# A change to a kernel

A Trainium2 kernel in raw Bass. Each change is traced through the code before it is run; then its result is given, and at the end why.

## The inputs

From the reference program:

~~~python
D_MODEL = 1024
BATCH = 1
SEQ = 512
DEPTH = 1
D_MIX = D_MODEL
C_CONV = D_MIX // 2
C_POOL = D_MIX - C_CONV
CONV_HEADS = 8
CONV_WIDTH = 31
POOL_WINDOWS = (2, 4, 8, 16)
N_POOL_GROUPS = len(POOL_WINDOWS)
POOL_GROUP = C_POOL // N_POOL_GROUPS
D_IN = 2 * C_CONV + C_POOL
D_FF = ((8 * D_MODEL // 3 + 255) // 256) * 256
RMS_EPS = 1e-6
LN_EPS = 1e-5
DEPTH_2 = 2
CHUNK = 64
Q_BLOCK = 128
N_A_LAYERS = DEPTH_2 // 2
N_B_LAYERS = DEPTH_2 - N_A_LAYERS
HEAD_DIM = 64
FOX_HEADS = D_MODEL // HEAD_DIM
DIFF_HEADS = D_MODEL // (2 * HEAD_DIM)
DIFF_V_DIM = 2 * HEAD_DIM
D_FF_2 = 2816
CONV_WIDTH_2 = 3
ROPE_THETA = 10000.0
RMS_EPS_2 = 1e-5
DN_ALPHA = (2 * DEPTH_2) ** 0.25
DN_BETA = (8 * DEPTH_2) ** -0.25
_drawn_inputs = setup_inputs
def setup_inputs(seed=0):
    out = dict(first_inputs(seed))
    for name, value in second_inputs(seed + 1).items():
        if name != "x":
            out[name + "_2"] = value
    return out
def setup_inputs(seed=0):
    import zlib
    import numpy as np
    out = dict(_drawn_inputs(seed))
    spreads = {}
    factors = {'b_in': 5.846, 'ln_b': 5.491, 'b_subln_g_2': 8.0, 'ffn_conv_b_2': 6.331}
    for name, (base, spread) in spreads.items():
        noise = np.random.default_rng([zlib.crc32(name.encode()), seed]).standard_normal(out[name].shape)
        drawn = base * np.exp(spread * noise) if base else spread * noise
        out[name] = __import__('jax').numpy.asarray(drawn.astype(out[name].dtype))
    for name, factor in factors.items():
        out[name] = (out[name] * factor).astype(out[name].dtype)
    return out
~~~

## The kernel

This version passes the check below. Parts that the changes do not touch are left out, as marked.

~~~python
from contextlib import ExitStack, contextmanager
import numpy as np
import concourse.bass as bass
from concourse import mybir
P = 128
S = 512
D = 1024
DT = D // P
QT = S // P
C_CONV = 512
CT = C_CONV // P
TAPS = 31
WINDOWS = (2, 4, 8, 16)
PAD = 16
D_FF = 2816
FT = D_FF // P
HEAD = 64
FOX_HEADS = D // HEAD
CHUNK = 64
KEYS = S - P
RMS_EPS, LN_EPS, SUB_EPS = 1e-6, 1e-5, 1e-5
ALPHA = 4.0 ** 0.25
LAMBDA_INIT = 0.8 - 0.6 * float(np.exp(-0.3))
MASKED = -1.0e30
UNITS = DT
UNIT = (8, 8, 4, 4)
LN_EXP_SET = 6
DOWN = (6, 6, 5, 5)
assert sum(DOWN) == FT
F32 = mybir.dt.float32
F32R = mybir.dt.float32r
BF16 = mybir.dt.bfloat16
ALU = mybir.AluOpType
ACT = mybir.ActivationFunctionType
AX_X = mybir.AxisListType.X
OPEN = 1
RAW = 2
SLOTS = 4
HALF = S // 2
LAST_DOWN = (3, 3, 8, 8)
assert sum(LAST_DOWN) == FT
STAGES = {}
_item, _turn = 0, DT
for _name, _n, _t in (("in", 12, 12), ("out", 8, 8), ("gu0", 2 * FT, 2 * FT), ("down0", 8 * len(DOWN), 8),
                      ("qkv1", 4 * UNITS, 4 * UNITS), ("out1", 8, 8), ("gu1", 2 * FT, 2 * FT),
                      ("down1", 8 * len(DOWN), 8), ("qkv2", 4 * UNITS, 4 * UNITS), ("out2", 8, 8),
                      ("gu2", 2 * FT, 2 * FT), ("down2", 8 * len(DOWN), 8)):
    STAGES[_name] = (_item, _turn)
    _item, _turn = _item + _n, _turn + _t
# ... lines 50 to 57 stand in the diff
NORMS = ["x", "conv", "out", "down0", "out1", "down1", "out2", "down2"]
NORM = [0, 2, 3, 4, 5, 6, 7]
CENTRED = [NORMS.index(x) for x in ("conv", "out1", "down1", "out2", "down2")]
WIDEN_AT = 1
TILES_OF_HALF = ((0, 1), (1, 1), (2, 2), (4, 2), (6, 2))
ENDS = ["out", "down0", "out1", "down1", "out2", "down2"]
TAIL = {x: (6, 7) if x[0] == "o" else (7,) for x in ENDS}
TAIL_BASE = {x: sum(len(TAIL[y]) for y in ENDS[:i]) for i, x in enumerate(ENDS)}
SUM_BASE = {x: OPEN + sum(DT - len(TAIL[y]) for y in ENDS[:i]) for i, x in enumerate(ENDS)}
def stat(n, h=0):
    return n + 1 if n < 2 else 2 * n - 1 + h
def centred_stat(n, h=0):
    i = CENTRED.index(n)
    return 1 if i == 0 else 2 * i + h
def half_tile(m, h, t):
    return 2 * DT * (m - 1) + DT * h + t
def centred_tile(m, h, t):
    return 2 * DT * (m - 3) + DT * h + t
ROWS0 = {}
_row = 0
for _name, _n in (("g_mix", 8), ("b_in", 12), ("b_dw", 4), ("ln_g", 4), ("ln_b", 4), ("s_pool", 4),
                  ("g_ffn", 8), ("g_final", 8), ("ln_attn_g_2", 16), ("ln_attn_b_2", 16),
                  ("ln_ffn_g_2", 16), ("ln_ffn_b_2", 16), ("b_subln_g_2", 1)):
    ROWS0[_name] = (_row, _n)
    _row += _n
ROWS_OF = [_row, TAPS * CT, 2 * 44, 2 * 44, 2 * 44, 2 * 44]
class Nth:
    def __init__(self, base, it=0, per=0):
        if isinstance(it, int):
            base, it, per = base + it * per, 0, 0
        self.base, self.it, self.per = base, it, per
    def __add__(self, k):
        return Nth(self.base + k, self.it, self.per)
    def times(self, m, k=0):
        return Nth(self.base * m + k, self.it, self.per * m)
    def n(self, k=0):
        return self.base + k if isinstance(self.it, int) else self.it * self.per + (self.base + k)
    def slot(self, size):
        assert self.per % size == 0
        return self.base % size
    def round(self, size, k=0):
        if isinstance(self.it, int):
            return self.base // size + k
        assert self.per % size == 0
        return self.it * (self.per // size) + (self.base // size + k)
class Chain:
    def __init__(self, eng, sem):
        self.eng, self.sem, self.count, self.it, self.per = eng, sem, 0, None, 0
    def did(self, ins):
        ins.then_inc(self.sem, 1)
        self.count += 1
    def sync(self, but=0):
        if self.it is None:
            self.eng.wait_ge(self.sem, self.count - but)
        else:
            self.eng.wait_ge(self.sem, self.it * self.per + self.count)
    def link(self, ins):
        self.did(ins)
        self.sync()
    @contextmanager
    def loop(self, times, per, first=0):
        start = self.count
# ... lines 120 to 124 left out
def two_blocks(nc, A, out):
    ctx = ExitStack()
    with ctx:
# ... lines 128 to 289 left out
        s_done = sems("s_done", 2)
# ... lines 291 to 319 left out
        a_in, a_out = cols(A["a_w_in_2"][0]), cols(A["a_w_out_2"][0])
# ... lines 321 to 323 left out
        def down_part(i):
            t, j = divmod(i, 4)
# ... lines 326 to 345 left out
        def last_unit(u):
            return isinstance(u.it, int) and u.base == UNITS - 1
        def weave_units(Fori, part, apart=0):
            part(Nth(0), None)
            part(Nth(1), Nth(0))
            with Fori(0, (UNITS - 2) // 2 - apart) as it:
                for j in range(2):
                    part(Nth(2 + j, it, 2), Nth(1 + j, it, 2))
            for u in range(UNITS - 2 * apart, UNITS):
                part(Nth(u), Nth(u - 1))
            part(None, Nth(UNITS - 1))
        block = ctx.enter_context(nc.Block())
        @block.sync
        def _(sp):
            def load(g, src, kt=DT):
                if not (isinstance(g.it, int) and g.base < RAW):
                    sp.wait_ge(w_lo, g.times(2).n(2 * (1 - RAW)))
                sp.dma_start(raw[:, g.slot(RAW), 0:kt, 0:src.shape[2]], src).then_inc(w_landed[g.slot(RAW)], 16)
            def stage(name, times, per, source):
                with sp.Fori(0, times) as it:
                    for j in range(per):
                        load(Nth(STAGES[name][0] + j, it, per), *source(it, j))
            xv = A["x"][0].rearrange("(q p) d -> p q d", p=P)
            for q in range(QT):
                sp.dma_start(xin[:, q, :], xv[:, q, :]).then_inc(x_in[q], 16)
            def load_in(n):
                kind, c = IN_ORDER[n]
                c += {"gate": CT, "value": 0, "pool": 2 * CT}[kind]
                if n == 2:
                    sp.wait_ge(w_lo, 4)
                load(Nth(n), w_in[:, :, c * P:(c + 1) * P])
            def rows(i, r, src, signal):
                n = src.shape[0]
                sp.dma_start(prow[r:r + n, i, :], src).then_inc(signal, 16)
            load_in(0)
            load_in(1)
            for name, (r, n) in ROWS0.items():
                if name == "g_mix":
                    continue
                src = A[name]
                if len(src.shape) == 1:
                    src = src.rearrange("(t p) -> t p", p=P)
                else:
                    src = src.rearrange("l (t p) -> (l t) p", p=P)
                rows(0, r, src, rows0_in)
            load_in(2)
            load_in(3)
            rows(1, 0, A["w_dw"][0].rearrange("j (c p) -> (j c) p", p=P), par_in)
            for layer in range(2):
                taps = A["ffn_conv_w_2"][layer].rearrange("j (c p) -> j c p", p=P)
                rows(2 + 2 * layer, 0, taps[0], par_in)
                rows(2 + 2 * layer, 44, taps[1], par_in)
                rows(3 + 2 * layer, 0, taps[2], par_in)
                rows(3 + 2 * layer, 44, A["ffn_conv_b_2"][layer].rearrange("(c p) -> c p", p=P), par_in)
            sp.dma_start(wpool[:, :, :], A["w_pool"][0].rearrange("i g h -> g i h")).then_inc(small_in, 16)
            for n in range(4, 12):
                load_in(n)
            def tiles(w, first=0):
                def source(it, j):
                    return (w[:, :, bass.ds(it * 4 * P + (first + j) * P, P)],)
                return source
            def pairs(wa, wb, first_b=0):
                def source(it, j):
                    return ((wa, wb)[j % 2][:, :, bass.ds(it * 2 * P + (j // 2 + (first_b if j % 2 else 0)) * P, P)],)
                return source
            def down(name, w):
                def source(it, j):
                    k0, kt = down_part(j)
                    return (w[:, k0:k0 + kt, bass.ds(it * 2 * P + j // 4 * P, P)], kt)
                stage(name, DT // 2 - 1, 8, source)
                for i in range(4 * (DT - 2), 4 * DT):
                    k0, kt = down_part(i)
                    load(Nth(STAGES[name][0] + i), w[:, k0:k0 + kt, i // 4 * P:(i // 4 + 1) * P], kt)
            stage("out", 2, 4, tiles(w_out0))
            stage("gu0", FT // 2, 4, pairs(w_gate, w_up))
            down("down0", downs[0])
            def pack_q(u):
                turn = STAGES["qkv1"][1] + 4 * u
                if u == 0:
                    sp.wait_ge(bias_ones, 1)
                sp.wait_ge(bank_read[0], turn // 2 + 1)
                for e in range(2):
                    r = slice(HEAD * e, HEAD * e + HEAD)
                    sp.dma_start(QX[0:HEAD, u % 2, e, :].bitcast(F32), part_h[0][r, :].bitcast(F32)).then_inc(q_packed, 16)
                    sp.dma_start(QX[HEAD:P, u % 2, e, :].bitcast(F32), part_l[0][r, :].bitcast(F32)).then_inc(q_packed, 16)
# ... lines 431 to 450 stand in the diff
                        sp.dma_start(KB[HEAD + lo:HEAD + lo + 1, e, :].bitcast(F32), CC[h:h + 1, :].bitcast(F32)).then_inc(k_packed, 16)
            def fox_load(u, j):
                g = Nth(STAGES["qkv1"][0] + 4 * u + j)
                c = j if j < 2 else 2
                src = a_in[:, :, c * D + u * P:c * D + (u + 1) * P]
                if j < 2:
                    load(g, src)
                else:
                    load(g, src[:, 4 * (j - 2):4 * (j - 1), :], 4)
            def load_gates():
                sp.wait_ge(item_done, STAGES["qkv1"][0])
                sp.dma_start(wf[:, :, :], a_in[:, :, 3 * D:3 * D + FOX_HEADS]).then_inc(wf_in, 16)
                sp.dma_start(small[0:FOX_HEADS, 48:49], A["a_b_f_2"].rearrange("o h -> h o")).then_inc(wf_in, 16)
            for n in range(4 * UNITS + 8):
                u, j = divmod(n - 4, 4)
                if n == 4:
                    load_gates()
                if n == 4 or n == 5:
# ... lines 469 to 485 stand in the diff
                sp.wait_ge(w_lo, g.times(2).n(2 * (1 - RAW)))
                sp.dma_start(raw[:, g.slot(RAW), :, 0:HEAD], lower).then_inc(first_map[g.slot(RAW)], 16)
                sp.dma_start(raw[:, g.slot(RAW), :, HEAD:P], upper).then_inc(w_landed[g.slot(RAW)], 16)
            def diff_load(u, j):
                g = Nth(STAGES["qkv2"][0] + 4 * u + j)
                if j < 2:
                    w = (b_q, kv_w[:, :, 0:D])[j]
                    halves_in(g, w[:, :, u * HEAD:(u + 1) * HEAD], w[:, :, D // 2 + u * HEAD:D // 2 + (u + 1) * HEAD])
                else:
                    load(g, kv_w[:, 4 * (j - 2):4 * (j - 1), D + u * P:D + (u + 1) * P], 4)
            def pad_q(u):
                if u == 0:
                    sp.wait_ge(zeros_ready, 2)
                else:
                    for c in range(2):
                        sp.wait_ge(s_done[c], 4 * (UNITS + u))
                slot, lo_count = u % 2, 2 * u + 1
                for z, x, ready, count in ((QHZ, QKH, qk_hi, 2 * UNITS + lo_count), (QLZ, QKL, qk_lo, lo_count + OPEN)):
                    sp.wait_ge(ready, count)
                    for c in range(2):
                        for r in rows_of_map(c):
                            sp.dma_start(z[r, c, :].bitcast(F32), x[r, slot, 0, :].bitcast(F32)).then_inc(q_padded, 16)
            def load_rope():
                sp.wait_ge(item_done, STAGES["qkv2"][0])
                sp.dma_start(rope[:, 0, :], A["rope"][0]).then_inc(rope_in, 16)
                for b in range(4):
                    r = 0 if b >= 2 else 32
                    sp.dma_start(rope[32 * b:32 * b + 32, 1, :], A["rope"][1][r:r + 32, :]).then_inc(rope_in, 16)
                sp.dma_start(lamr[:, :], A["b_lambda_2"].rearrange("o a d -> o (a d)")).then_inc(rope_in, 16)
            for n in range(4 * UNITS + 8):
# ... lines 516 to 529 stand in the diff
            for n in range(2 * QT):
                q, half = divmod(n, 2)
                sp.wait_ge(*y_ready(n))
                sp.dma_start(ov[:, q, half * S:(half + 1) * S], yout[:, n, :]).then_inc(y_out, 16)
            sp.wait_ge(y_out, 16 * 2 * QT)
        @block.gpsimd
        def _(pool):
            own = Chain(pool, gv)
            def low(g, kt=DT, turned=False, of=range(2), count=1):
                s = g.slot(SLOTS)
                for half in of:
                    ks = halves(kt)[half]
                    wl, x, wh = WL[:, s, ks, :], raw[:, g.slot(RAW), ks, :], WH[:, s, ks, :].bitcast(F32)
                    if turned:
                        wl, x, wh = (maps_of_half(WL[:, s], half), half_of_maps(raw[:, g.slot(RAW)], half),
                                     maps_of_half(WH[:, s].bitcast(F32), half))
                    pool.wait_ge(w_hi, g.times(2).n(half + 1) if len(of) == 2 else count)
                    pool.tensor_tensor(wl, x, wh, ALU.subtract).then_inc(w_lo, 1)
            pool.memset(ident[:, :], 0.0).then_inc(consts, 1)
            pool.memset(ones[:, :], 1.0).then_inc(consts, 1)
            pool.wait_ge(consts, 1)
            pool.affine_select(out=identr[:, :], in_=ident[:, :], compare_op=ALU.not_equal, fill=1.0,
                               base=0, pattern=[[-1, P]], channel_multiplier=1).then_inc(consts, 1)
            for c in range(CT):
                pool.memset(ppad[:, c, 0:PAD], 0.0).then_inc(consts, 1)
                pool.memset(upad[:, c, 0:TAPS - 1], 0.0).then_inc(consts, 1)
            for c in range(2):
                pool.memset(psums[:, c, 0:PAD], 0.0).then_inc(consts, 1)
            for c in range(PAD):
                pool.memset(cnts[:, c:c + 1], float(c + 1)).then_inc(consts, 1)
            pool.memset(masks[:, :, :].bitcast(F32), 0.0).then_inc(consts, 1)
            done = 3 + 2 * CT + 2 + PAD + 1
            pool.wait_ge(consts, done)
            pool.affine_select(out=masks[:, 0, :], in_=masks[:, 0, :].bitcast(F32), compare_op=ALU.is_ge, fill=MASKED,
                               base=0, pattern=[[-1, P]], channel_multiplier=1).then_inc(consts, 1)
            pool.memset(masks[0:CHUNK, 1, CHUNK:P].bitcast(F32), MASKED).then_inc(consts, 1)
            for n, q in enumerate(slots):
                pool.memset(small[:, 64 + n:65 + n], 0.0).then_inc(q, OPEN)
            def lows_of_halves(m, follower):
                for h in range(2):
                    c = slice(h * HALF, (h + 1) * HALF)
                    for t, n in TILES_OF_HALF:
                        src = pairs_of[(DT * h + t) // 2 % 3][:, t % 2:t % 2 + n, :] if m == 1 else xres[:, t:t + n, c]
                        pool.wait_ge(x_top, half_tile(m, h, t) + n)
                        pool.tensor_tensor(XL[:, t:t + n, c], src, XH[:, t:t + n, c].bitcast(F32), ALU.subtract).then_inc(x_lo, n)
                    if h == 0:
                        low(Nth(STAGES[follower][0] + 2), UNIT[2] if follower[0] == "q" else DT)
            for half in range(2):
                for g in range(2):
                    low(Nth(g), of=[half], count=2 * half + g + 1)
            pool.wait_ge(x_lo, DT // 2)
            for t in range(DT // 2, DT):
                pool.wait_ge(x_hi, t + 1)
                pool.tensor_tensor(XL[:, t, :], ring[t % 4], XH[:, t, :].bitcast(F32), ALU.subtract).then_inc(x_lo, 1)
            def pooled(i):
                w = WINDOWS[i]
                n = in_item("pool", i)
                pool.wait_ge(bank_read[n % 2], (DT + n) // 2 + 1)
                src, d, side = ppad[:, i, :], 1, 0
                while d < w:
                    dst = psums[:, side, :]
                    own.link(pool.tensor_tensor(dst[:, PAD:], src[:, PAD:], src[:, PAD - d:PAD + S - d], ALU.add))
# ... lines 592 to 653 left out
            lows_of_halves(2, "qkv1")
# ... lines 655 to 657 left out
            for j in range(3):
                low(Nth(STAGES["qkv1"][0] + j + 3), (UNIT[3:] + UNIT[:3])[j])
            with pool.Fori(1, UNITS) as it:
                for j in range(4):
                    low(Nth(STAGES["qkv1"][0] + j + 2, it, 4), (UNIT[2:] + UNIT[:2])[j])
            lows("out1")
# ... lines 664 to 666 left out
            lows_of_halves(4, "qkv2")
# ... lines 668 to 673 left out
            def rope_sum(iu, j):
                pool.wait_ge(bank_read[j], iu.times(4, STAGES["qkv2"][1] + j).round(2, 1))
                pool.tensor_tensor(qk[:, :], qk[:, :], rot_sin[:, :], ALU.add).then_inc(roped, 1)
            def rope_low(iu, j):
                pool.wait_ge(qk_hi, iu.times(2, 2 * UNITS + j).n(1))
                pool.tensor_tensor(QKL[:, iu.slot(2), j, :], qk[:, :], QKH[:, iu.slot(2), j, :].bitcast(F32),
                                   ALU.subtract).then_inc(qk_lo, 1)
            def next_low(iu, j):
                low(iu.times(4, STAGES["qkv2"][0] + j + 2), (UNIT[2:] + UNIT[:2])[j], j >= 2 and not last_unit(iu))
            def unit_lows(iu, au):
                if au is None:
# ... lines 685 to 692 left out
                if iu is not None:
# ... lines 694 to 696 left out
                if iu is not None:
# ... lines 698 to 705 left out
            sub_low(Nth(UNITS - 1))
# ... lines 707 to 711 left out
        def _(pe):
# ... lines 713 to 731 left out
            def two_items(name, ready, order=tuple(range(DT))):
                g, u = STAGES[name]
                for k in order:
                    ready(k)
                    for j in range(2):
# ... lines 737 to 739 left out
                        elif k == DT // 2 and name == "in":
# ... lines 741 to 764 left out
            def half_item(name, i, b, hi, lo, k0, kt, h, a=0, z=None, first=True, last=True):
# ... lines 766 to 768 left out
                for k in range(a, kt if z is None else z):
# ... lines 770 to 955 left out
            def unit_steps(name, u):
                turn0 = STAGES[name][1]
                item0 = STAGES[name][0]
                for tile in range(3):
                    for k in range(DT):
# ... lines 961 to 963 left out
                        elif k == 0:
                            bank_free(u.times(4, turn0 + tile))
                        step(u.times(4, item0 + part), tile % 2, XH, XL, k - kk, kk, UNIT[part],
                             part < 3, part != 2, tile < 2 and name == "qkv2")
                        yield
            def unit_steps_fed(name, m):
                stage_in_halves(name, m)
                if name == "qkv1":
                    head_gates()
                turn0, item0 = STAGES[name][1], STAGES[name][0]
                for k in range(DT):
                    step(Nth(item0 + 2 + k // 4), 3 if name == "qkv1" else 2, XH, XL, k - k % 4, k % 4, 4, k < 4, k >= 4)
# ... lines 976 to 981 left out
            def score(n, used, slot, i):
# ... lines 983 to 988 left out
                pe.matmul(sc[c][:, q], identr[:, :], masks[:, 1, :], start=False, stop=True).then_inc(s_done[c], 1)
            def score_packed(n, used, slot, i):
# ... lines 991 to 995 left out
                pe.matmul(sc[c][:, q], identr[:, :], masks[:, 0, :], start=False, stop=True).then_inc(s_done[c], 1)
# ... lines 997 to 1027 left out
            def fox_slot(u):
                slot = u.slot(2)
                def work_of(sl):
                    if sl == 1 and not first_unit(u):
                        turn_v("qkv1", u)
# ... lines 1033 to 1040 left out
                    if sl >= 10:
                        e = sl - 10
                        pe.wait_ge(pt_l[e], u.times(4, 4).n() + OPEN)
                        pe.wait_ge(bank_read[1], u.times(4, STAGES["qkv1"][1] + 3).round(2, 1))
                        attend(e, slot, u)
                return work_of
            def fox_part(iu, au):
                if au is None:
                    unit_steps_fed("qkv1", 2)
                elif iu is None:
# ... lines 1051 to 1053 left out
                    weave(out_steps("out1", ready, range(DT - 1)), fox_slot(au), (0,) * 3 + (2,) * 9)
                    for _ in out_steps("out1", ready, [DT - 1]):
                        pass
                elif first_unit(au):
                    pe.wait_ge(bias_ones, 1)
                    weave(unit_steps("qkv1", iu), fox_slot(au), FIRST_FOX_STEPS, DT, lambda: turn_v("qkv1", au))
                else:
                    weave(unit_steps("qkv1", iu), fox_slot(au), FOX_STEPS)
            pe.wait_ge(consts, CONSTS)
            weave_units(pe.Fori, fox_part)
            stage("out1", OH, OL)
            gate_and_up("gu1", 3)
            down("down1", 1)
            def diff_slot(u):
                slot = u.slot(2)
                first = 4 * UNITS
                def work_of(sl):
# ... lines 1071 to 1075 left out
                    if sl == 1 and not first_unit(u):
                        turn_v("qkv2", u)
# ... lines 1078 to 1087 left out
                    if sl == 11:
                        for b in range(2):
                            pe.wait_ge(pt_l[b], u.times(2, first + 2).n() + OPEN)
                        pe.wait_ge(bank_read[1], u.times(4, STAGES["qkv2"][1] + 3).round(2, 1))
                        attend(0, slot, u + UNITS)
# ... lines 1093 to 1096 left out
            def diff_part(iu, au):
                if au is None:
                    unit_steps_fed("qkv2", 4)
                elif iu is None:
# ... lines 1101 to 1106 left out
                elif first_unit(au):
                    weave(unit_steps("qkv2", iu), diff_slot(au), FIRST_DIFF_STEPS, DT, lambda: turn_v("qkv2", au))
                else:
                    weave(unit_steps("qkv2", iu), diff_slot(au), DIFF_STEPS)
# ... lines 1111 to 1116 left out
            for n in range(2 * QT):
                q, half = divmod(n, 2)
# ... lines 1119 to 1125 left out
        def _(act):
# ... lines 1127 to 1140 left out
            def root(n, h=None):
                qs = slice(0, QT) if h is None else slice(2 * h, 2 * h + 2)
                act.wait_ge(var_ready, stat(n, h or 0))
                act.activation(rstd[:, qs], var[:, qs], ACT.Sqrt).then_inc(rstd_ready, 1)
            def norm_in_halves(m, follower=None, gain=None, copies=lambda h: None):
# ... lines 1146 to 1169 left out
                def tops(h, p, tiles=range(2)):
# ... lines 1171 to 1173 left out
                    for t, w in TILES_OF_HALF:
                        if t // 2 != p or t % 2 not in tiles:
                            continue
# ... lines 1177 to 1234 left out
            for n, (kind, c) in enumerate(IN_ORDER):
# ... lines 1236 to 1245 left out
                elif kind == "pool":
# ... lines 1247 to 1290 left out
            def hidden_hi(it, j, name):
                act.wait_ge(bank_read[1], Nth(STAGES[name][1] + 2 * j + 1, it, 4).round(2, 1))
                act.activation(HH[:, bass.ds(it * 2 + j, 1), :], hid[:, j:j + 1, :], ACT.Copy).then_inc(h_hi, 1)
            warm(ACT.Silu)
            def gate_hidden(it, j):
                g = Nth(STAGES["gu0"][0] + 2 * j, it, 4)
                act.wait_ge(item_done, g.n(1))
                act.wait_ge(bank_read[1], Nth(STAGES["gu0"][1] + 2 * j + 1, it, 4).round(2, -1))
                act.activation(act_g[:, j, :], ff_banks(it, j)[0][:, :], ACT.Silu).then_inc(bank_read[0], 1)
                high(g + 3)
                hidden_hi(it, j, "gu0")
                high(g + 4)
            for j in range(2):
                gate_hidden(0, j)
            with act.Fori(1, FT // 2) as it:
                for j in range(2):
                    gate_hidden(it, j)
            highs_of_down("down0")
            warm(ACT.Sqrt)
            norm_in_halves(2, "qkv1")
            act.wait_ge(wf_in, 32)
            act.activation(wf_h[:, :, :], wf[:, :, :], ACT.Copy).then_inc(wf_split, 1)
            def head_gates():
                act.wait_ge(gate_a, 1)
                act.activation(gate_e, gate_e, ACT.Exp).then_inc(gate_b, 1)
                act.wait_ge(gate_b, 1)
                act.activation(gate_e, gate_e, ACT.Ln, bias=1.0).then_inc(gate_b, 1)
            act.add_instruction(mybir.InstLoadActFuncSet(name=nc.get_next_instruction_name(), act_func_set_id=LN_EXP_SET,
                                                         engine=mybir.EngineType.Activation, ins=[], outs=[]))
            def exps(n, used):
                c, k = n % 2, (n // 2 + 1) * P
                act.wait_ge(mx[c], used.n(1))
                act.activation(pmap[:, n % 4, 0:k], sc[c][:, 0:k], ACT.Exp, bias=small[:, n % 4:n % 4 + 1],
                               accum_out=small[:, 4 + n % 4:5 + n % 4]).then_inc(ex[c], 1)
            def map_hi(b, used, head, i):
                act.wait_ge(t_done[b], used.n(1))
                act.activation(keys_of(PTH, head, i),
                               tb[b][:, 0:(i + 1) * P].rearrange("p (j q) -> p j q", q=P), ACT.Copy).then_inc(pt_h[b], 1)
            def value_hi(layer, u):
                act.wait_ge(v_turned, u.n(layer * UNITS + 1))
                act.activation(VH[:, u.slot(2), :], bank[1][:, :], ACT.Copy).then_inc(v_hi, 1)
            def value_out(name, iu):
                act.wait_ge(item_done, iu.times(4, STAGES[name][0] + 4).n())
                src = ob[1 if name == "qkv1" else 0] if first_unit(iu) else bank[0]
                act.activation(vt[:, :], src[:, :], ACT.Copy).then_inc(bank_read[0], 1)
            def unit_high(name, iu, j):
                turned = j >= 2 and name == "qkv2" and not last_unit(iu)
                if turned:
                    act.wait_ge(first_map[j - 2], iu.times(16, 16).n(16))
                high(iu.times(4, STAGES[name][0] + j + 2), (UNIT[2:] + UNIT[:2])[j], turned)
            SLOT_OF_ITEM = (4, 8, 10, 12)
            def fox_part(iu, au):
                for sl in range(13):
                    if au is not None:
                        if sl == 2:
                            value_hi(0, au)
                        if sl < 8:
                            exps(sl, au.times(4, sl // 2))
                        if 2 <= sl < 10:
                            n = sl - 2
                            map_hi(n % 2, au.times(4, n // 2), n % 2, n // 2)
# ... lines 1352 to 1357 stand in the diff
                        j = SLOT_OF_ITEM.index(sl)
                        if j < 2:
                            act.wait_ge(item_done, iu.times(4, STAGES["qkv1"][0] + j + 1).n())
                            if au is not None:
                                act.wait_ge((q_packed, k_packed)[j], iu.times(16 * (6, 10)[j]).n())
                            act.activation(part_h[j], bank[j][:, :], ACT.Copy,
                                           scale=1.0 if j else HEAD ** -0.5).then_inc(qk_hi, 1)
                        if au is None:
                            if j == 2:
# ... lines 1367 to 1373 stand in the diff
            weave_units(act.Fori, fox_part)
            highs("out1")
            warm(ACT.Sqrt)
            norm_in_halves(3, "gu1", "attn")
            def conv_hidden(name, layer):
                warm(ACT.Silu)
                def hidden(it, j):
                    g = Nth(STAGES[name][0] + 2 * j, it, 4)
                    for side, dst in ((0, act_g), (1, hid)):
                        act.wait_ge(item_done, g.n(1 + side))
                        if side == 0:
                            act.wait_ge(hid_ready[j], Nth(FT * (layer - 1) + j, it, 2).round(2) + OPEN)
                        else:
                            act.wait_ge(h_lo[j], Nth(FT * layer + j, it, 2).round(2) + OPEN)
                        n = it * 2 + (j + FT * side)
                        act.activation(dst[:, j, :], ff_banks(it, j)[side][:, :], ACT.Identity, bias=ff_par(layer - 1, 3, n),
                                       scale=ff_par(layer - 1, 2, n)).then_inc(ff_lin[side], 1)
                        high(g + side + 3)
                    act.wait_ge(bank_read[0], Nth(STAGES[name][1] + 2 * j, it, 4).round(2, 1))
                    act.activation(act_g[:, j, :], act_g[:, j, :], ACT.Silu).then_inc(g_act, 1)
                    act.wait_ge(hid_ready[j], Nth(FT * (layer - 1) + j, it, 2).round(2, 1) + OPEN)
                    act.activation(HH[:, bass.ds(it * 2 + j, 1), :], hid[:, j:j + 1, :], ACT.Copy).then_inc(h_hi, 1)
                for j in range(2):
                    hidden(0, j)
                with act.Fori(1, FT // 2) as it:
                    for j in range(2):
                        hidden(it, j)
            conv_hidden("gu1", 1)
            highs_of_down("down1")
            warm(ACT.Sqrt)
            norm_in_halves(4, "qkv2", "ffn")
            def sub_root(u):
                act.wait_ge(sub_var, u.n(1))
                act.activation(osq[:, :], ob[1][:, :], ACT.Ln, bias=small[:, 46:47], scale=1.0 / P).then_inc(sub_ln, 1)
                act.wait_ge(sub_ln, u.n(1))
                act.activation(osq[:, :], osq[:, :], ACT.Exp, scale=-0.5).then_inc(sub_rs, 1)
            def sub_high(u):
                act.wait_ge(sub_n, u.n(1))
                act.activation(OH[:, at(u), :], osb[:, :].rearrange("p (a s) -> p a s", a=1), ACT.Copy).then_inc(sub_hi, 1)
# ... lines 1413 to 1419 stand in the diff
                    unit_high("qkv2", iu, 1)
                    unit_high("qkv2", iu, 2)
                    rope_hi(iu, 0)
                    act.wait_ge(lam_c, 1)
                    act.activation(lam_row[1], lam_row[0], ACT.Exp).then_inc(lam_c, 1)
                    value_out("qkv2", iu)
                    rope_hi(iu, 1)
                    unit_high("qkv2", iu, 3)
                    return
                before = None if first_unit(au) else au + -1
                for sl in range(13):
                    if sl == 2:
                        value_hi(1, au)
                        if before is not None:
                            sub_root(before)
                    if sl in (4, 6, 8, 10):
                        i = sl // 2 - 2
                        map_hi(i % 2, au.times(2, first + i // 2), 0, i)
                    if sl < 8:
                        exps(sl, au.times(4, first + sl // 2))
                    if sl == 4 and before is not None:
                        sub_high(before)
                    if iu is not None:
                        if sl in HIGH_AT:
                            unit_high("qkv2", iu, HIGH_AT.index(sl))
                        if sl in (6, 10):
                            rope_hi(iu, (sl - 6) // 4)
# ... lines 1447 to 1452 stand in the diff
                        act.wait_ge(o_read[0], au.n(UNITS + 1) + OPEN)
                        act.activation(osq[:, :], osb[:, :], ACT.Square).then_inc(sub_sq, 1)
            act.add_instruction(mybir.InstLoadActFuncSet(name=nc.get_next_instruction_name(), act_func_set_id=LN_EXP_SET,
                                                         engine=mybir.EngineType.Activation, ins=[], outs=[]))
            weave_units(act.Fori, diff_part, 1)
            sub_root(Nth(UNITS - 1))
            sub_high(Nth(UNITS - 1))
            highs("out2")
            warm(ACT.Sqrt)
            norm_in_halves(5, "gu2", "attn")
            conv_hidden("gu2", 2)
            highs_of_down("down2", True)
            warm(ACT.Sqrt)
            def copies(h):
                for n in ((0, 1, 2, 3), (4, 6))[h]:
                    act.wait_ge(y_turned, n + 1)
                    act.activation(yout[:, n, :], y_bank[n][:, :], ACT.Copy).then_inc(y_copied[0], 1)
            norm_in_halves(6, None, "ffn", copies=copies)
        @block.vector
        def _(dve):
            own = Chain(dve, dv)
            def add_squares(x, count):
                own.link(dve.tensor_tensor(tmp[0], x, x, ALU.mult))
                dve.tensor_tensor(ssq, ssq, tmp[0], ALU.add).then_inc(*count)
            def clear_sums():
                own.did(dve.memset(ssum, 0.0))
                own.link(dve.memset(ssq, 0.0))
            dve.memset(small[:, 46:47], SUB_EPS).then_inc(eps_set, 1)
            def rows_of_x(q):
                for b in range(2):
                    dve.wait_ge(turned_x, 2 * q + b + 1)
                    dve.tensor_copy(xres[:, 4 * b:4 * b + 4, q * P:(q + 1) * P],
                                    bank[b][:, :].rearrange("p (t s) -> p t s", s=P)).then_inc(bank_read[b], 1)
            def rows_out(i):
                n = ROWS_OF[i]
                own.did(dve.tensor_copy(par[:, i * P:i * P + n], turned_rows(i)))
            def moments(n, width, eps, h=None):
                centred = n in CENTRED
                qs = slice(0, QT) if h is None else slice(2 * h, 2 * h + 2)
                w = wide_rstd[h] if h is not None else ob[1] if centred else first_sums
                at_sums = QT if h is None else 2
                count = stat(n, h or 0)
                dve.wait_ge(stats_done, count)
                if centred:
                    own.link(dve.tensor_scalar(mean[:, qs], w[:, at_sums:2 * at_sums], 1.0 / width, None, ALU.mult))
                    own.link(dve.tensor_tensor(square[:, qs], mean[:, qs], mean[:, qs], ALU.mult))
                    own.link(dve.scalar_tensor_tensor(out=var[:, qs], in0=w[:, 0:at_sums], scalar=1.0 / width, in1=square[:, qs],
                                                      op0=ALU.mult, op1=ALU.subtract))
                    own.link(dve.tensor_scalar(var[:, qs], var[:, qs], 0.0, eps, ALU.max, ALU.add))
                else:
                    own.link(dve.tensor_scalar(var[:, qs], w[:, 0:at_sums], 1.0 / width, eps, ALU.mult, ALU.add))
                dve.reciprocal(var[:, qs], var[:, qs]).then_inc(var_ready, 1)
                dve.wait_ge(rstd_ready, count)
                if centred and h is not None:
                    dve.scalar_tensor_tensor(out=mean[:, qs], in0=mean[:, qs], scalar=-1.0, in1=rstd[:, qs],
                                             op0=ALU.mult, op1=ALU.mult).then_inc(shift_ready, 1)
                elif centred:
                    dve.tensor_tensor(mean[:, qs], mean[:, qs], rstd[:, qs], ALU.mult).then_inc(shift_ready, 1)
            def centre(n, t, x, dst):
                own.link(dve.tensor_tensor(dst, x, sc[0][:, :], ALU.mult))
                if t == 0:
# ... lines 1514 to 1610 left out
            def taps(c, a, b):
                for j in range(a, b):
# ... lines 1613 to 1617 left out
                    elif j == 1:
# ... lines 1619 to 1700 left out
            def row_max(n, used):
                c = n % 2
                dve.wait_ge(s_done[c], used.n(1))
# ... lines 1704 to 1709 left out
            def value_lo(layer, u):
                dve.wait_ge(v_hi, u.n(layer * UNITS + 1))
                dve.tensor_tensor(VL[:, u.slot(2), :], bank[1][:, :], VH[:, u.slot(2), :].bitcast(F32), ALU.subtract).then_inc(bank_read[1], 1)
            def fox_part(iu, au):
                for sl in range(13):
                    if au is not None:
# ... lines 1716 to 1735 left out
                    if iu is not None and sl in (4, 8):
# ... lines 1737 to 1741 left out
                if au is None:
# ... lines 1743 to 1745 left out
            residual("out1", 1, ALPHA, "attn")
# ... lines 1747 to 1789 left out
            def rope_products(iu, j):
                scale = 1.0 if j else HEAD ** -0.5
                dve.wait_ge(item_done, iu.times(4, STAGES["qkv2"][0] + j + 1).n())
# ... lines 1793 to 1805 left out
            def combine(au, i):
                k, m = (i + 1) * P, 2 * (i % 2)
                for c in range(2):
                    dve.wait_ge(ex[c], au.times(4, 4 * UNITS + i).n(1) + OPEN)
# ... lines 1810 to 1815 left out
            def diff_part(iu, au):
                first = 4 * UNITS
                if au is None:
# ... lines 1819 to 1822 left out
                for sl in range(11):
# ... lines 1824 to 1829 left out
                    if iu is not None and sl in (5, 9):
# ... lines 1831 to 1837 left out
            head_scaled(Nth(UNITS - 1))
            dve.wait_ge(sub_n, UNITS)
            dve.wait_ge(sub_lo, UNITS + OPEN)
# ... lines 1841 to 1870 left out
~~~

## The check

Each version is built for the chip and then run in the instruction-level simulator with its race detector on. The run must end, and the outputs must be finite and agree with the reference within bounds. A version can fail by a data race, a semaphore race, a deadlock, NaN or inf, wrong values, a read of memory that it has not written, or a refusal by the build. The simulator fills memory that was never written with NaN and refuses most reads of bytes that still belong to an earlier tile. The race detector takes semaphore waits and drains, with what follows from them, as order. Queue order serves between TensorE's matmuls and transposes, except in the row-tile case below; on another engine it does not order a compute instruction's write after an earlier compute instruction's read, whatever the distance. It also counts as data races, when nothing orders them, two engines on one PSUM bank and 32-partition quadrant, reads included; two matmuls from different row tiles of one tiling mode into one bank and quadrant; and two Pool instructions in which different Q7 cores both read or both write the same 16 partitions, the cores being counted from each operand's start partition. A wait on an engine's compute instruction covers its earlier compute instructions. Most reads of SBUF or PSUM bytes last written under another tensor's name are refused, padding included.

## Change 1, to the kernel above

~~~diff
--- before.py
+++ after.py
@@ -50,8 +50,8 @@
 IN_ORDER = [("gate", 0), ("value", 0), ("pool", 0), ("pool", 1), ("gate", 1), ("value", 1),
             ("gate", 3), ("value", 3), ("gate", 2), ("value", 2), ("pool", 2), ("pool", 3)]
 PE_TILE = 3
-FOX_STEPS = (2,) * 12
-FIRST_FOX_STEPS = (0, 0, 1, 1, 2, 2, 2, 2, 2, 2, 1, 1)
+FOX_STEPS = (2,) * 10 + (4, 0)
+FIRST_FOX_STEPS = (0, 0, 1, 1, 2, 2, 2, 2, 2, 2, 2, 0)
 DIFF_STEPS = (1, 1, 2, 2, 2, 2, 2, 3, 2, 3, 4, 0)
 FIRST_DIFF_STEPS = (0, 0, 0, 2, 2, 2, 2, 2, 1, 2, 3, 0)
 DIAG_CHUNK = 8
@@ -431,20 +431,18 @@
                     sp.dma_start(QB[0:HEAD, u % 2, e, :].bitcast(F32), part_h[0][r, :].bitcast(F32)).then_inc(q_packed, 16)
             def pack_k(u):
                 turn = STAGES["qkv1"][1] + 4 * u + 1
-                if u:
-                    for c in range(2):
-                        sp.wait_ge(s_done[c], 4 * u)
                 sp.wait_ge(bank_read[1], turn // 2 + 1)
                 for e in range(2):
                     r = slice(HEAD * e, HEAD * e + HEAD)
                     sp.dma_start(KX[0:HEAD, e, :].bitcast(F32), part_l[1][r, :].bitcast(F32)).then_inc(k_packed, 16)
                     sp.dma_start(KX[HEAD:P, e, :].bitcast(F32), part_h[1][r, :].bitcast(F32)).then_inc(k_packed, 16)
                     sp.dma_start(KB[0:HEAD, e, :].bitcast(F32), part_h[1][r, :].bitcast(F32)).then_inc(k_packed, 16)
-                if u:
-                    pack_bias(u)
             def pack_bias(u):
                 if u == 0:
                     sp.wait_ge(cc_ready, 2)
+                else:
+                    for c in range(2):
+                        sp.wait_ge(s_done[c], 4 * u)
                 for e in range(2):
                     for lo in range(2):
                         h = 32 * lo + 2 * u + e
@@ -469,17 +467,17 @@
                     fox_load(1, j)
                 if 0 <= u < UNITS and j == 0:
                     pack_q(u)
+                if 0 < u < UNITS and j == 1:
+                    pack_bias(u)
+                if n == 6:
+                    pack_bias(0)
+                if 6 <= n < 4 * UNITS:
+                    fox_load(*divmod(n, 4))
+                elif n >= 4 * UNITS:
+                    c = n - 4 * UNITS
+                    load(Nth(STAGES["out1"][0] + c), a_out[:, :, c * P:(c + 1) * P])
                 if 0 <= u < UNITS and j == 1:
                     pack_k(u)
-                if n == 6:
-                    pack_bias(0)
-                if n == 4 or n == 5:
-                    continue
-                if n < 4 * UNITS:
-                    fox_load(*divmod(n, 4))
-                else:
-                    c = n - 4 * UNITS
-                    load(Nth(STAGES["out1"][0] + c), a_out[:, :, c * P:(c + 1) * P])
             stage("gu1", FT // 2, 4, pairs(ff_in[0], ff_in[0], FT))
             down("down1", downs[1])
             def halves_in(g, lower, upper):
@@ -516,14 +514,14 @@
                 u, j = divmod(n - 5, 4)
                 if n == 4:
                     load_rope()
-                if 0 <= u < UNITS and j == 0:
-                    pad_q(u)
                 if n < 4 * UNITS:
                     diff_load(*divmod(n, 4))
                 else:
                     c = n - 4 * UNITS
                     g, w = Nth(STAGES["out2"][0] + c), b_out[:, :, c * P:(c + 1) * P]
                     load(g, w)
+                if 0 <= u < UNITS and j == 0:
+                    pad_q(u)
             stage("gu2", FT // 2, 4, pairs(ff_in[1], ff_in[1], FT))
             down("down2", downs[2])
             ov = out[0].rearrange("(q p) d -> p q d", p=P)
@@ -1352,6 +1350,8 @@
                         if sl >= 11:
                             e = sl - 11
                             r = slice(HEAD * e, HEAD * e + HEAD)
+                            if e and iu is not None:
+                                value_out("qkv1", iu)
                             act.wait_ge(o_done[e], au.n(1))
                             act.activation(OH[r, at(au), :], ob[e][r, :].rearrange("p (a s) -> p a s", a=1), ACT.Copy).then_inc(o_hi, 1)
                     if iu is not None and sl in SLOT_OF_ITEM:
@@ -1367,7 +1367,7 @@
                                 head_gates()
                             if j < 3:
                                 unit_high("qkv1", iu, j + 1)
-                        if j == 3:
+                        if j == 3 and au is None:
                             value_out("qkv1", iu)
                         if au is not None:
                             unit_high("qkv1", iu, j)
@@ -1413,7 +1413,7 @@
             def rope_hi(iu, j):
                 act.wait_ge(roped, iu.times(2, j + 1).n())
                 act.activation(QKH[:, iu.slot(2), j, :], qk[:, :], ACT.Copy).then_inc(qk_hi, 1)
-            HIGH_AT = (3, 5, 8, 11)
+            HIGH_AT = (3, 5, 8)
             def diff_part(iu, au):
                 first = 4 * UNITS
                 if au is None:
@@ -1447,6 +1447,7 @@
                     if sl == 12:
                         if iu is not None:
                             value_out("qkv2", iu)
+                            unit_high("qkv2", iu, 3)
                         act.wait_ge(o_done[0], au.n(UNITS + 1))
                         act.wait_ge(sub_lo, au.n() + OPEN)
                         act.activation(osb[:, :], ob[0][:, :], ACT.Copy).then_inc(o_read[0], 1)
~~~

### Trace

1. The hunks in order.
- `FOX_STEPS` becomes ten 2s, then 4, 0. `FIRST_FOX_STEPS` ends 2, 2, 2, 0. These set PE projection steps per attention slot.
- `pack_k` loses its `s_done` wait and its tail call of `pack_bias`. `pack_bias(u>0)` gains the `s_done` waits. Buffers are KX, KB, CC, with `k_packed`.
- The SP loop for qkv1 becomes `pack_q`, `pack_bias`, load, `pack_k`.
- The qkv2 SP loop puts `pad_q` after the load (QHZ, QLZ, QKH, QKL, `q_padded`).
- ACT `fox_part` moves `value_out` (bank[0] to vt) ahead of the `o_done[1]` wait when `au` exists. The `j == 3` call stays only for `au is None`.
- ACT `diff_part` moves `unit_high(…, 3)` from slot 11 to slot 12, after `value_out`.

2. Step counts. `unit_steps` yields 3*8 = 24 times. New `FOX_STEPS` is 20+4+0 = 24 in 12 entries, as before. `FIRST_FOX_STEPS` is 0+0+1+1+7*2+0 = 16, plus `DT` = 8 run first, giving 24. No step is dropped.

3. Do the steps moved earlier need anything new? Up to entry 9 the running sum is 20 both ways. Old entry 10 ran steps 20 and 21, and entry 11 ran 22 and 23; now entry 10 runs all four. Steps 20 to 23 are tile 2, k = 4..7, all of item 4u+3, and step 20 was already in entry 10. For the first unit only the final step moves from entry 11 to 10. The bank wait is at k == 0, well before. The needed item was already required one slot earlier, so this closes on the arithmetic.

4. Removed wait in `pack_k`: can its DMAs overwrite KX and KB[0:64] while scores of unit u-1 read them? At n = 4u+5, j = 1, u > 0, SP runs `pack_bias(u)` first: `for c in range(2): sp.wait_ge(s_done[c], 4 * u)`. Then it issues the bias rows, the load, and `pack_k(u)`. The condition `0 < u < UNITS and j == 1` matches every `pack_k` with u > 0. Unit 1: n = 9 waits for 4 on each semaphore. Unit 4: n = 21 waits for 16. Unit 7: n = 33 waits for 28. These sequencer waits hold back the later DMA issues, so the write follows the reads. Unit 0 has no earlier readers; `pack_k(0)` at n = 5 and `pack_bias(0)` at n = 6 keep their old order.

5. Could `k_packed` be miscounted? Per unit there are 6 DMAs from `pack_k` and 4 from `pack_bias`, 160 in all, matching `iu.times(16 * (6, 10)[j])`. ACT waits for 160u before rewriting part_h[1]. The suspicion is that bias increments of unit u stand in for unfinished `pack_k(u-1)` DMAs, since DMA completion is unordered. Those bias DMAs start only after `s_done` reaches 4u, so scores of u-1, which use the packed keys, have finished. The PE wait before those scores is in left-out lines; if it asks for the unit's full count, 160u was already reached. A partial count there cannot be seen.

6. Deadlock through the load now ahead of `pack_k(u)`. At n = 4u+5 `load` waits for `w_lo` of 2g-2, that is lows through unit u's item 3. ACT raises that item's high by `unit_high("qkv1", iu, 1)` at slot 8 of the part (u, u-1). Before it stand `item_done` for item 4u+1 and `k_packed` 160u, neither produced by `pack_k(u)`. Its raw data was loaded at n = 4u+3. Pool's loop is just `low` in item order. `pack_k(u)` feeds scores of the following part. For u = 1: load 9 needs low 7, high 7 needs load 7; no cycle. For u = 7: out1 c = 1 needs low 31, the same shape. No return edge appears.

7. Loop conversion. n = 4, 5 load by `fox_load(1, j)` above and fail `6 <= n`; n = 6..31 load units; n = 32..39 load out1 c = 0..7. Every item is loaded once, in the old order, so raw slots alternate as before.

8. `value_out` moved. For `au` and `iu` both present it runs once, at sl = 12 with e = 1. It waits for `item_done` of item 4iu+3's completion. PE finishes all steps by entry 10, which precedes `attend(1)` in slot 11 whether steps come before or after a slot's work. Those steps do not wait for ACT's slot 12. vt was last read by `turn_v` at PE slot 1, and ACT's `value_hi` at sl 2 waited for `v_turned`. With `au` None the `j == 3` branch runs it; with `iu` None neither does. bank[0] is read after PE's finished write, and `bank_free` of turn 4u+4 covers the next write. `bank_read[0]` gets the same number of increments.

9. `pad_q` after the load. At n = 4u+5 the load needs low of item 4u+3, whose high is at ACT sl 5 (j = 1) of part (u, u-1). That part's scores need `pad_q(u-1)`, issued at n = 4u+1 behind load 4u+1, which needs low 4u-1 from the preceding part. No cycle. For u = 0, ACT does `unit_high(…, 1)` first, so load 5 proceeds, then `pad_q(0)` meets its `qk_hi` wait. The waits before writing QHZ and QLZ travelled with `pad_q`. At n = 33, out2 c = 1 loads, then `pad_q(7)` runs. QKH slots return two units later, after scores that use the padded data.

10. `unit_high(…, 3)` at sl 12. It handles item 4u+5, now loaded before `pad_q`. ACT waits first for the value tile; `DIFF_STEPS` finishes by entry 10. Could Pool, blocked in `next_low(iu, 3)`, hold something PE needs before that? Pool's order is left out. `rope_sum(…, 1)` must already precede it, since ACT's `rope_hi` at sl 10 came before the old sl 11 high. The `sub_lo` wait in sl 12 stands after `unit_high`, so a `sub_low` queued later in Pool is still reachable. Next part's tile 1 is the first consumer. The count stays four highs per unit: 3, 5, 8, 12.

11. Weighing. No printed line shows a fault. The riskiest access is the KX/KB overwrite by `pack_k(u)`, closed by the `s_done[c]` waits now in `pack_bias(u)`, issued earlier on SP. What remains is left-out waits: a partial `k_packed` count and Pool's order in the diff part. The forecast is that the check will be passed.

Verdict before the run: it passes the check (chance of passing: 83 in 100).

### Result

The version deadlocked.

~~~text
DeadlockException: Deadlock detected!
simulate(): machine quiescent with 48 timeline(s) still parked — deadlock:
  core 0 I-10545: parked on SemWait { wait: SyncWait { sync_type: semaphore, id: 133, ant_name: Some("stats_done"), wait_mode: sem_ge_imm, wait_value: Some(5), wait_reg: None }, receive_overhead_ns: 7 }
  core 0 I-1400: parked on SemWait { wait: SyncWait { sync_type: semaphore, id: 113, ant_name: Some("w_hi"), wait_mode: sem_ge_imm, wait_value: Some(193), wait_reg: None }, receive_overhead_ns: 35 }
  core 0 I-271: parked on SemWait { wait: SyncWait { sync_type: semaphore, id: 115, ant_name: Some("item_done"), wait_mode: sem_ge_imm, wait_value: Some(96), wait_reg: None }, receive_overhead_ns: 0 }
[cut]
~~~

## Trying a fix

Step 7 reads the rewritten qkv1 loop wrongly. `for n in range(4 * UNITS + 8)` begins at 0, but `if 6 <= n < 4 * UNITS` accepts neither 0 to 3, nor does any other branch. The old code excluded only 4 and 5. So items 96 to 99, unit 0's weights, are never loaded. In the message `item_done` 96 is the wait in `load_gates`, reached at n = 4. `w_hi` 193 is `low` for g = 96, half 0: 2 * 96 + 1. `stats_done` 5 is `stat(3, 0)`, the down0 norm. ACT is likely parked on item 96's missing `w_landed` before down0 can end; its line is cut. The repair must restore four loads, in order. Widening this condition does that and keeps `pack_k` behind the load. The qkv2 loop has no such gap.

~~~diff
--- before.py
+++ after.py
@@ -472,5 +472,5 @@
                 if n == 6:
                     pack_bias(0)
-                if 6 <= n < 4 * UNITS:
+                if n < 4 or 6 <= n < 4 * UNITS:
                     fox_load(*divmod(n, 4))
                 elif n >= 4 * UNITS:
~~~

SP now loads n = 0 to 3, then 4 and 5 through `fox_load(1, j)`, then 6 to 31: 32 items, each once, with raw slots alternating. No pack call runs at n below 4, so the old order returns there. The new attention order was never reached by the failed run. Bias DMAs counted in `k_packed` before those of `pack_k`, and Pool's left-out order in the diff part, could still hide a fault. Neither shows one in the printed lines. Chance of passing: 82 in 100.

The patched version passed the check.

The run confirms that restoring the four loads ends the deadlock and that the version meets the check; the patched version was not run on a chip. The patch cures the fault, adds no order and gives up no part of the change. The same four loads could instead stand in a loop of their own before this one. ACT's wait on `w_landed` remains a guess at left-out lines, marked likely. No hunk was tested alone.

## Why change 1 failed

A wait whose increments no reachable instruction makes never ends. The rule comes from the code and the message. Before the change, `if n == 4 or n == 5: continue` skipped two trips only, and `if n < 4 * UNITS:` took all the remaining trips of the `qkv1` loads, the first four included. A chip would hang too; the Trainium skill's page on debugging hangs lists unsatisfiable semaphore waits as a usual cause.

The trace in hindsight. Step 7 went wrong. It wrote "n = 4, 5 load by `fox_load(1, j)` above and fail `6 <= n`; n = 6..31 load units" and concluded "Every item is loaded once, in the old order". The list began at 4, and the first four trips were never put through the new condition. Step 11 carried the error on: its "No printed line shows a fault" is false, since the new condition is printed in the diff.

A count would have shown it: two loads at n = 4, 5 and 26 at n = 6 to 31 make 28, against the 4 · 8 = 32 items of `qkv1`.

Step 6 could not catch this. It looked for cycles around `pack_k(u)`, worked through u = 1 and u = 7, and took the first items as loaded. A load that is never issued can stop the program without a cycle around `pack_k(u)`. The counts of steps 2, 4 and 5 hold on recounting.

To carry over. When a rewrite folds a `continue` into a range condition, run the loop from its first trip and total the loads against the stage's item count.
